# A change to a kernel

A Trainium2 kernel in Tile for eight cores. Each change is traced through the code before it is run; then its result is given, and at the end why.

## The inputs

From the reference program:

~~~python
D_MODEL = 1024
BATCH = 1
SEQ = 1024
DEPTH = 1
CTX_LEN = 256
GRID_W = 64
CHUNK = 128
RET_HEADS = 4
RET_QK_DIM = 128
RET_V_DIM = 128
RET_WIDTH = RET_HEADS * RET_V_DIM
GMLP_GROUPS = 4
GMLP_GROUP_DIM = 128
GMLP_WIDTH = GMLP_GROUPS * GMLP_GROUP_DIM
MIX_WIDTH = RET_WIDTH + GMLP_WIDTH
IN_COLS = 4 * RET_WIDTH + 2 * GMLP_WIDTH
D_FF = 2816
N_MOD = 9
ROPE_BASE = 10000.0
EPS = 1e-6
kernel_name = "hybrid_retention_gmlp_macaron_dit"
_drawn_inputs = setup_float32
def setup_float32(seed: int = 0) -> dict:
    key = jax.random.key(0)
    ks = jax.random.split(key, 20)
    f32 = jnp.float32
    nrm = lambda k, s, sc: jax.random.normal(k, s, f32) * sc
    base_rate = np.log(-np.log(1.0 - 2.0 ** (-5.0 - np.arange(RET_HEADS)))).astype(np.float32)
    ret_decay = jnp.asarray(base_rate)[None, None, :] + nrm(ks[12], (DEPTH, 2, RET_HEADS), 0.05)
    return {
        "x": nrm(ks[0], (BATCH, SEQ, D_MODEL), 1.0),
        "c": nrm(ks[1], (BATCH, D_MODEL), 1.0),
        "ctx": nrm(ks[2], (BATCH, CTX_LEN, D_MODEL), 1.0),
        "c_ctx": nrm(ks[3], (D_MODEL,), 1.0),
        "w_ada": nrm(ks[4], (DEPTH, D_MODEL, N_MOD * D_MODEL), 0.02),
        "b_ada": nrm(ks[5], (DEPTH, N_MOD * D_MODEL), 0.02),
        "norm_g": 1.0 + nrm(ks[6], (DEPTH, 3, D_MODEL), 0.02),
        "ffn1_w1": nrm(ks[7], (DEPTH, D_MODEL, 2 * D_FF), D_MODEL ** -0.5),
        "ffn1_w2": nrm(ks[8], (DEPTH, D_FF, D_MODEL), D_FF ** -0.5),
        "w_in": nrm(ks[9], (DEPTH, D_MODEL, IN_COLS), D_MODEL ** -0.5),
        "ret_decay": ret_decay,
        "gmlp_ws": nrm(ks[10], (DEPTH, GMLP_GROUPS, CHUNK, CHUNK), 0.5 * CHUNK ** -0.5),
        "gmlp_bs": 1.0 + nrm(ks[11], (DEPTH, GMLP_GROUPS, CHUNK), 0.02),
        "w_out": nrm(ks[13], (DEPTH, MIX_WIDTH, D_MODEL), MIX_WIDTH ** -0.5),
        "ffn2_w1": nrm(ks[14], (DEPTH, D_MODEL, 2 * D_FF), D_MODEL ** -0.5),
        "ffn2_w2": nrm(ks[15], (DEPTH, D_FF, D_MODEL), D_FF ** -0.5),
        "final_g": 1.0 + nrm(ks[16], (D_MODEL,), 0.02),
    }
def setup_float32(seed=0):
    import zlib
    import numpy as np
    out = dict(_drawn_inputs(seed))
    spreads = {}
    factors = {}
    for name, (base, spread) in spreads.items():
        noise = np.random.default_rng([zlib.crc32(name.encode()), seed]).standard_normal(out[name].shape)
        drawn = base * np.exp(spread * noise) if base else spread * noise
        out[name] = __import__('jax').numpy.asarray(drawn.astype(out[name].dtype))
    for name, factor in factors.items():
        out[name] = (out[name] * factor).astype(out[name].dtype)
    return out
def setup_inputs():
    return {k: jnp.asarray(v).astype(jnp.bfloat16) for k, v in setup_float32(0).items()}
~~~

## The kernel

This version passes the check below. Parts that the changes do not touch are left out, as marked.

~~~python
import numpy as np
import concourse.tile as tile
from concourse import mybir, bass
from concourse.libnrt import (
    PhysicalAddress,
    TRN2_NUM_CORES_PER_NODE,
    get_dma_mask_from_physical,
    logical_to_physical_core_id,
)
NODE = TRN2_NUM_CORES_PER_NODE
BF = mybir.dt.bfloat16
F32 = mybir.dt.float32
AF = mybir.ActivationFunctionType
OP = mybir.AluOpType
ENG = mybir.EngineType
EPS = 1e-6
# ... lines 17 to 23 stand in the diff
    g = ("core_a", "core_b")
    return {
        "x": (None, g, None),
        "ctx": (None, g, None),
        "ffn1_w2": (None, "hbm", None),
        "ffn2_w2": (None, "hbm", None),
    }
def _tables():
# ... lines 32 to 37 left out
    cs = np.stack([np.cos(ang), -np.sin(ang), np.sin(ang)], 1)
    rope = np.stack([cs, cs * KS], 1).astype(np.float32)
# ... lines 40 to 49 left out
    for jt in (0, 1):
# ... lines 51 to 68 left out
    return dict(
        rope=rope, zx=zx, zc=zc, xi=xi, ej=ej.astype(bf), mk=mk.astype(bf), wt=wt, sel=sel.astype(bf),
        idb=np.eye(128).astype(bf), idf=np.eye(16, dtype=np.float32),
    )
def kernel(tc, ins, outs):
# ... lines 74 to 88 left out
    ):
        V, A, PE, SP, PL = nc.vector, nc.scalar, nc.tensor, nc.sync, nc.gpsimd
        def mm_tile(dtype=F32, w=512):
            return mmp.tile([128, w], dtype, name="mm", tag="mm")
        def tp_tile(dtype=BF, w=512):
            return stp.tile([128, w], dtype, name="tp", tag="tp")
# ... lines 95 to 98 left out
        rowsB2 = act.tile([16, 512], F32, name="rowsB2")
        r1 = [[act.tile([128, 2, w], BF, name=f"r1_{w}_{j}") for j in range(4)] for w in (192, 128)]
        r3 = [[act.tile([128, 4, 128], BF, name=f"r3_{t}_{j}") for j in (0, 1)] for t in (0, 1)]
        rC = [act.tile([128, 512], BF, name=f"rC_{i}") for i in range(3)]
        rS = [act.tile([128, 256], BF, name=f"rS_{i}") for i in range(3)]
        r4 = [[act.tile([128, b - a], BF, name=f"r4_{t}_{a}") for a, b in PIECES[t]] for t in (0, 1)]
# ... lines 105 to 108 left out
        A.dma_start(out=craw[0:8, :], in_=ins["c"][0].rearrange("(k p) -> k p", p=128))
        A.dma_start(out=craw[8:16, :], in_=ins["c_ctx"].rearrange("(k p) -> k p", p=128))
        idb = cst.tile([128, 128], BF, name="idb")
        A.dma_start(out=idb[:], in_=T["idb"][:, :])
        w_ada = ins["w_ada"][0].rearrange("(k p) c -> p k c", p=128)
        wada = [None] * 3
# ... lines 115 to 117 left out
        def load_ada(i, ks=slice(0, 8)):
            n = ada_n[i]
            if wada[i] is None:
                wada[i] = wts.tile([128, 8, 512], BF, name="wada", tag="wada")[:, :, 0:n]
# ... lines 122 to 135 left out
        PL.dma_start(out=graw[:], in_=ins["norm_g"][0].rearrange("n (k p) -> (n k) p", p=128))
        idf = cst.tile([16, 16], F32, name="idf")
        PL.dma_start(out=idf[:], in_=T["idf"][:, :])
# ... lines 139 to 143 left out
        def load(dst, src, after=None):
            i = SP.dma_start(out=dst, in_=src)
            if after is not None:
                tc.add_manual_dep(i.ins, after.ins.name, sync_dep, reason="paced")
        def load_w1(name, c, after=None):
# ... lines 149 to 151 left out
            for side in (0, 1):
# ... lines 153 to 156 left out
                )
                pair.append(w)
            return pair
        def load_w2(name, i, after=None):
            w = slot()[:, 0 : 11 * 256].rearrange("p (k c) -> p k c", k=11)
            load(w, ins[name][0].rearrange("(k p) c -> p k c", p=128)[:, :, i * 256 : (i + 1) * 256], after)
# ... lines 163 to 168 stand in the diff
        V.memset(ones[:], 1.0)
        n_sem = 3 + 8 + 2 + 4 + 5 + 2
        with tc.collective(replica_groups=[list(range(8))], shared_outs=shared, sems=n_sem) as cc:
            sems = list(cc.sems)
            sA, sB1, sB2 = sems[0:3]
            s1, sS, sC, s3, s4, s5 = sems[3:11], sems[11], sems[12], sems[13:17], (sems[17:19], sems[19:22]), sems[22:24]
            def pair_send(dst, src, sem):
                for arm in tc.SwitchCoreId([ENG.Pool], n=NODE):
                    ph = arm.pa.phys
                    pd = PhysicalAddress.from_phys(ph ^ 1)
                    cc.remote_dma(
                        dst, src, remote_sem=sem, pid=pd.pnc, routing_id=pd.rid,
# ... lines 181 to 183 left out
            def warm(n):
                p = tp_tile(F32, 128)
                for _ in range(n):
                    PE.matmul(p[:, 0:128], ones[:], ones[:], start=True, stop=True)
            warm(34)
            csl = cst.tile([16, 128], BF, name="csl")
# ... lines 190 to 194 left out
            mT = cst.tile([128, 72, 2], F32, name="mT")
            def ada_send(i, rows, sem):
                n = ada_n[i]
                ps = mm_tile()
                for k in range(8):
                    PE.matmul(ps[0:2, 0:n], cT[:, k, :], wada[i][:, k, :], start=(k == 0), stop=(k == 7))
                mine = cst.tile([2, 512], F32, name="mine", tag="mine")[:, 0:n]
                ev = V.tensor_tensor(out=mine, in0=ps[0:2, 0:n], in1=brow[i][:], op=OP.add)
                inc = cc.remote_dma_broadcast_einops(rows[:], mine, remote_sem=sem, repeat="R p f -> S (R p) f")
                cc.wait_inc(sem, inc, acquire=[rows[:]])
                return ev
            def ada_recv(i, rows):
                nb = ada_n[i] // 128
                tp = tp_tile(F32, w=nb * 16)
                for j in range(nb):
                    PE.transpose(tp[:, j * 16 : (j + 1) * 16], rows[:, j * 128 : (j + 1) * 128], idf[:])
                b0 = ada_off[i] // 128
                V.tensor_copy(
                    out=mT[:, b0 : b0 + 8 * nb, :].rearrange("p (r j) s -> p j r s", j=nb),
                    in_=tp[:, 0 : nb * 16].rearrange("p (j r s) -> p j r s", j=nb, s=2),
                )
            def acol(name, n, m):
                a = cst.tile([128, 8, 2], F32, name=name)
                V.scalar_tensor_tensor(
                    out=a[:], in0=mT[:, m * 8 : m * 8 + 8, :], scalar=1.0,
# ... lines 220 to 229 stand in the diff
                A.activation(out=z[:], in_=epst[:], func=func)
            def diagonals(r, n):
                ds = []
                for j in range(n):
                    dgt = wrk.tile([128, 128], BF, name="dgt", tag="dgt")
                    V.tensor_scalar(out=dgt[:], in0=idb[:], scalar1=r[:, j : j + 1], scalar2=None, op0=OP.mult)
                    ds.append(dgt)
                return ds
            def spread(items, n, ps=None, eng=None, lo=0):
                ps = ps or mm_tile()
                for dgt, o, w in items:
                    k = w if dgt is not None else 1
                    PE.matmul(ps[:, o : o + w], ones[0:k, :], (ones if dgt is None else dgt)[0:k, 0:w], start=True, stop=True)
                rf = wrk.tile([128, 322], BF, name="rf", tag="rf", bufs=4)
                if eng is None:
                    A.copy(out=rf[:, lo:n], in_=ps[:, lo:n])
                else:
                    eng.tensor_copy(out=rf[:, lo:n], in_=ps[:, lo:n])
                return rf
            ev_mine = ada_send(0, rowsA, sA)
# ... lines 250 to 259 left out
            for j, (tile_, m) in enumerate(((ct, 64), (xt[0], 128), (xt[1], 128))):
                jk = wrk.tile([128, 1024], BF, name="f2k", tag="f2k", bufs=4)
# ... lines 262 to 267 left out
            for d in range(8):
                tp = mm_tile(BF, 320)
# ... lines 270 to 289 left out
            h1 = [act.tile([128, 322], BF, name="hmod", tag=f"h{d}") for d in range(8)]
            for lo, hi, o, c in ((64, 192, 194, 0), (0, 64, 130, 1), (192, 320, 0, 0)):
                for d in range(8):
                    if c:
                        PL.tensor_copy(out=h1[d][:, 128:130], in_=mT[:, d, 0:2])
                    src = xT[d // 2][:, d % 2, lo:hi]
# ... lines 296 to 318 left out
            def decay_steps():
# ... lines 320 to 324 left out
                xiw = cst.tile([128, 2, 2, 256], BF, name="xiw")
                ww = cst.tile([128, 2, 2, 4], F32, name="ww")
                M = [cst.tile([128, 512], BF, name=f"M{hh}") for hh in (0, 1)]
# ... lines 328 to 338 left out
                    arg = wrk.tile([128, 512], F32, name="f2k", tag="f2k", bufs=4)
# ... lines 340 to 362 left out
            def finish():
                while unfinished:
                    unfinished.pop()()
            def act_mul(pg, pu, rf, a, b, parts, hd):
                tg = wrk.tile([128, 322], F32, name="tg", tag="tg", bufs=2)
                V.tensor_tensor(out=tg[:, a:b], in0=pg[:, a:b], in1=rf[:, a:b], op=OP.mult)
                sg = wrk.tile([128, 322], BF, name="sg", tag="sg")
# ... lines 370 to 402 left out
            def run(g):
                for _ in g:
                    pass
# ... lines 406 to 418 left out
            fgr = cst.tile([128, 1024], BF, name="fgr")
# ... lines 420 to 433 left out
            V.tensor_scalar(out=gm2[:], in0=mT[:, 16:24, :], scalar1=0.5, scalar2=None, op0=OP.mult)
            a1 = acol("a1", 1, 4)
            steps = decay_steps()
            next(steps)
            zw, zcw, xiw, M, dg = (tabs[k] for k in ("zw", "zcw", "xiw", "M", "dg"))
            x1 = [act.tile([128, 2, 320], BF, name=f"x1_{j}") for j in range(4)]
            sq1 = [wrk.tile([128, 2, 320], BF, name="sq", tag="sq", bufs=4) for j in range(4)]
            halves = ((0, 192, ((64, 192, 0), (0, 64, 1))), (192, 320, ((192, 320, 0),)))
            snd1 = {}
            def down(half, d):
                lo, hi, parts = halves[half]
                n = hi - lo
                p = mm_tile()
                for k in range(11):
                    PE.matmul(
                        p[:, 0:n], w2a[d // 2][:, k, (d % 2) * 128 : (d % 2 + 1) * 128], hid[k][:, lo:hi],
                        start=(k == 0), stop=(k == 10),
                    )
                j = d // 2
                if d % 2 == 0:
# ... lines 454 to 460 stand in the diff
                    else:
                        ev = A.activation(out=s[:, d % 2, l - lo : h - lo], in_=p[:, l - lo : h - lo], func=AF.Copy, scale=gm2[:, d, c : c + 1])
                if d % 2:
                    pair_send(r1[half][j][:].rearrange("p a w -> p (a w)"), s.rearrange("p a w -> p (a w)"), s1[4 * half + j])
                    if half == 0:
                        own(half, j)
            def own(half, j):
                lo, hi, _ = halves[half]
                V.tensor_tensor(out=x1[j][:, :, lo:hi], in0=xT[j][:, :, lo:hi], in1=snd1[j], op=OP.add)
            def post(half, j):
                lo, hi, _ = halves[half]
                ev = V.tensor_tensor(out=x1[j][:, :, lo:hi], in0=x1[j][:, :, lo:hi], in1=r1[half][j][:], op=OP.add)
                xs = x1[j][:, :, lo:hi]
                if j % 2:
                    V.tensor_tensor(out=sq1[j][:, :, lo:hi], in0=xs, in1=xs, op=OP.mult)
# ... lines 476 to 482 stand in the diff
                n = hi - lo
                def scale(j):
                    V.tensor_tensor(
                        out=u2[j][:, :, lo:hi], in0=x1[j][:, :, lo:hi], in1=rf[:, 0:n].unsqueeze(1).to_broadcast([128, 2, n]), op=OP.mult
                    )
                def shift(j):
                    l, h, c = parts[0]
                    for d in (2 * j, 2 * j + 1):
                        modul(A if d % 2 else V, u2[j][:, d % 2, l:h], h2[d], l, h, a1, 3, d, c)
                scale(0)
                for j in (1, 2, 3):
                    scale(j)
                    shift(j - 1)
                shift(3)
            def norm1_ctx(ds):
                l, h, c = halves[0][2][1]
                for d in ds:
                    modul(V, u2[d // 2][:, d % 2, l:h], h2[d], l, h, a1, 3, d, c)
            def stat1(st, col, lo):
                for d in range(8):
# ... lines 503 to 538 stand in the diff
            def project_ctx(i, w, pc):
                for k in range(8):
                    PE.matmul(pc[0:64, i * 256 : (i + 1) * 256], h2[k][:, 0:64], w[:, k, :], start=(k == 0), stop=(k == 7))
            def ctx_done(pc):
                for e in range(4):
                    hh = e // 2
                    A.activation(
                        out=kzc[:, e], in_=pc[0:64, hh * 128 : (hh + 1) * 128], func=AF.Copy, scale=zcw[:, hh, e % 2 : e % 2 + 1]
                    )
                A.copy(out=vc[:], in_=pc[0:64, 256:512])
            vt, gv, kz, sgt = [], [], [], []
            qkT = act.tile([128, 4, 256], BF, name="qkT", tag="ejF0")
            kr = [act.tile([128, 4, 128], BF, name="kr", tag=f"kp0{t}") for t in (0, 1)]
            def proj_mm(t, p, lo, w):
                for k in range(8):
                    PE.matmul(
                        p[:, lo : lo + 256], h2[k][:, 64 + t * 128 : 192 + t * 128], w[:, k, :], start=(k == 0), stop=(k == 7)
                    )
            def project_kq(t):
                p1 = mm_tile()
# ... lines 559 to 567 left out
            rot = [wrk.tile([128, 4, 2, 64], BF, name="b1k", tag="b1k", bufs=4) for _ in (0, 1)]
            def rotate(t, p1, qk):
# ... lines 570 to 579 left out
                V.tensor_tensor(
                    out=kr[t][:, sl].rearrange("p q f -> p (q f)"), in0=rA[:, sl].rearrange("p q a f -> p (q a f)"),
                    in1=rB[:, sl].rearrange("p q a f -> p (q a f)"), op=OP.add,
                )
                if qk:
                    z = act.tile([128, 4, 128], BF, name="kz", tag=f"kp1{t}")
                    for e in range(4):
                        zs = zw[:, t, e // 2, e % 2 : e % 2 + 1]
                        if e == 3:
                            A.activation(out=z[:, e], in_=kr[t][:, 2 + e // 2], func=AF.Copy, scale=zs)
                        elif e == 0:
                            PL.tensor_scalar(out=z[:, e], in0=kr[t][:, 2 + e // 2], scalar1=zs, scalar2=None, op0=OP.mult)
                        else:
                            V.tensor_scalar(out=z[:, e], in0=kr[t][:, 2 + e // 2], scalar1=zs, scalar2=None, op0=OP.mult)
                    kz.append(z)
            def project_rest(t):
                p3 = mm_tile()
                proj_mm(t, p3, 0, wg)
                proj_mm(t, p3, 256, wvg)
                s = act.tile([128, 256], BF, name="sgt", tag=f"xT{2 + t}")
                g = act.tile([128, 256], F32, name="gv", tag=f"gs0{t}")
# ... lines 601 to 606 stand in the diff
                    PE.transpose(tp[:, q * 128 : (q + 1) * 128], kr[t][:, q, :], idb[:])
                V.tensor_copy(out=qkT[:, :, t * 128 : (t + 1) * 128], in_=tp[:].rearrange("p (q f) -> p q f", q=4))
            def state_send(src, recv, sem):
                for arm in tc.SwitchCoreId([ENG.Pool], n=2 * NODE):
                    ph = arm.pa.phys
                    g = arm.logical % 8 // 2
                    for d in (1, 2, 3):
                        to = ph ^ GROUP_XOR[d]
                        pd = PhysicalAddress.from_phys(to)
                        cc.remote_dma(
                            recv[d - 1][:], src(0 if g ^ d > g else 1), remote_sem=sem, pid=pd.pnc, routing_id=pd.rid,
# ... lines 618 to 622 left out
            project_v(0)
            st1c = st_tile()
            stat1(st1c, 0, 192)
            dgB = diagonals(rsqrt(st1c[:, 0:1], 1), 1)
            pc = mm_tile()
# ... lines 628 to 637 stand in the diff
            rotate(1, pk1, 0)
            STc = act.tile([128, 512], BF, name="STc", tag="xp1")
            pC = mm_tile()
            for e in range(4):
                hs = slice((e // 2) * 128, (e // 2 + 1) * 128)
                PE.matmul(pC[:, e * 128 : (e + 1) * 128], kzc[:, e], vc[:, hs], start=True, stop=True)
# ... lines 644 to 650 stand in the diff
                hs = slice((e // 2) * 128, (e // 2 + 1) * 128)
                o = (e % 2 * 2 + e // 2) * 128
                for t in (0, 1):
                    PE.matmul(pA[:, o : o + 128], kz[t][:, e], vt[t][:, hs], start=(t == 0), stop=(t == 1))
# ... lines 655 to 685 stand in the diff
            for b in (0, 1):
                p = mm_tile()
                for k in range(8):
                    PE.matmul(p[:, 0:256], wu[:, k, b * 128 : (b + 1) * 128], h2[k][:, 64:320], start=(k == 0), stop=(k == 7))
# ... lines 690 to 696 stand in the diff
                for d in range(4):
# ... lines 698 to 711 stand in the diff
                n = mid(2 + t)
                for gg in (0, 1):
                    gs = slice(gg * 128, (gg + 1) * 128)
                    m = 2 * t + gg
                    V.tensor_scalar(
                        out=n[:, gs], in0=gv[t][:, gs], scalar1=mv[:, m, 0:1], scalar2=rv[:, m : m + 1], op0=OP.subtract, op1=OP.mult
                    )
                vn.append(n)
            mixR = [mid(6), mid(7)]
            py, ms = [], []
            for t in (0, 1):
                p = mm_tile()
                for hh in (0, 1):
                    hs = slice(hh * 128, (hh + 1) * 128)
                    for jt in (0, 1):
                        PE.matmul(
                            p[:, hs], sc[hh][:, jt * 256 + t * 128 : jt * 256 + (t + 1) * 128], vt[jt][:, hs],
                            start=(hh == 0 and jt == 0), stop=False,
                        )
                py.append(p)
            for t in (0, 1):
                ts = slice(t * 128, (t + 1) * 128)
                for hh in (0, 1):
                    hs = slice(hh * 128, (hh + 1) * 128)
                    for dr in (0, 1):
                        PE.matmul(py[t][:, hs], qx[:, hh, dr, ts], Sb[:, hh * 2 + dr], start=False, stop=(hh == 1 and dr == 1))
            def readout(t):
                ss = wrk.tile([128, 2], F32, name="ss", tag="ss")
                for hh in (0, 1):
                    jk = wrk.tile([128, 512], BF, name="b1k", tag="b1k", bufs=4)
# ... lines 742 to 748 stand in the diff
                    V.scalar_tensor_tensor(
                        out=m[:, hs], in0=py[t][:, hs], scalar=rr[:, hh : hh + 1], in1=sgt[t][:, hs], op0=OP.mult, op1=OP.mult
                    )
                ms.append(m)
            mix = [None] * 4
            for gg in (0, 1):
                gs = slice(gg * 128, (gg + 1) * 128)
                p = mm_tile()
                o1 = ones[0:1, :]
                PE.matmul(p[:, 0:256], o1, bsr[:, gg].rearrange("o t q -> o (t q)"), start=True, stop=False)
                for t in (0, 1):
                    PE.matmul(p[:, t * 128 : (t + 1) * 128], vn[t][:, gs], wsT[:, gg], start=False, stop=(t == 1))
                if gg == 0:
                    readout(0)
                m = mid(4 + gg)
                V.tensor_tensor(out=m[:], in0=p[:, 0:256], in1=uT[gg][:], op=OP.mult)
                mix[2 + gg] = m
            readout(1)
            ada_recv(2, rowsB2)
# ... lines 768 to 770 left out
            po = {}
            def outproj_mm(t, i, srcs, first, last):
                ts = slice(t * 128, (t + 1) * 128)
                for dd in range(4):
                    d = i * 4 + dd
                    for n, o in enumerate(srcs):
                        PE.matmul(
                            po[t, i][:, dd * 128 : (dd + 1) * 128], wout[o // 2][:, o % 2, d * 128 : (d + 1) * 128], mix[o][:, ts],
                            start=(first and dd == 0 and n == 0), stop=(last and dd == 3 and n == len(srcs) - 1),
                        )
            def outproj_gmlp(t):
                for i in (0, 1):
                    po[t, i] = mm_tile()
                    outproj_mm(t, i, (2, 3), True, False)
            mix[0], mix[1] = mixR
            def flip(t):
                ts = slice(t * 128, (t + 1) * 128)
                tp = tp_tile(w=256)
                for hh in (0, 1):
                    hs = slice(hh * 128, (hh + 1) * 128)
                    PE.transpose(tp[:, hs], ms[t][:, hs], idb[:])
                for hh in (0, 1):
                    V.tensor_copy(out=mixR[hh][:, ts], in_=tp[:, hh * 128 : (hh + 1) * 128])
            x2 = [[act.tile([128, 4, 128], BF, name="x2", tag=f"x2{t}{i}") for i in (0, 1)] for t in (0, 1)]
            ev3 = []
# ... lines 796 to 805 stand in the diff
                    V.tensor_tensor(
                        out=x2[t][i][:, 2 * j : 2 * j + 2], in0=x1[i * 2 + j][:, :, 64 + t * 128 : 192 + t * 128],
                        in1=s[:, 2 * j : 2 * j + 2], op=OP.add,
                    )
            h3 = [act.tile([128, 322], BF, name="hmod", tag=f"h{d}") for d in range(8)]
            sq2 = {}
            def post2(t, i):
                ts = slice(t * 129, t * 129 + 128)
                ev = V.tensor_tensor(out=x2[t][i][:], in0=x2[t][i][:], in1=r3[t][i][:], op=OP.add)
                for dd in range(4):
                    d = i * 4 + dd
                    if dd == 3:
                        A.activation(out=h3[d][:, ts], in_=x2[t][i][:, dd], func=AF.Copy, scale=a2[:, d, 0:1])
                    else:
                        V.tensor_scalar(out=h3[d][:, ts], in0=x2[t][i][:, dd], scalar1=a2[:, d, 0:1], scalar2=None, op0=OP.mult)
                q = wrk.tile([128, 640], BF, name="sq", tag="sq", bufs=4)[:, 0:512].rearrange("p (a w) -> p a w", a=4)
                A.activation(out=q, in_=x2[t][i][:], func=AF.Square)
                sq2[t, i] = q
                return ev
# ... lines 825 to 833 left out
            post2(0, 0)
            outproj(1, 0)
            post2(0, 1)
            outproj(1, 1)
            for i in (0, 1):
                p = st_tile() if i else tp_tile(F32, 512)
                PE.matmul(p[:], sel[:, i, :], rb[:], start=True, stop=True)
                A.copy(out=g8[:, i * 512 : (i + 1) * 512], in_=p[:])
            st2 = st_tile()
            w2b = [load_w2("ffn2_w2", i, ev3[1 if i == 0 else 3]) for i in range(4)]
            hid2 = [act.tile([128, 320], BF, name="hid", tag=f"hid{k}") for k in range(11)]
            rf2 = {}
            SECOND = ((0, 129, ((0, 128, 128, 0),)), (128, 257, ((129, 257, 128, 128),)))
# ... lines 847 to 853 stand in the diff
            def up2(t, first=0, last=11):
                a, z, parts = SECOND[t]
                held = []
                n = 0
                for c, nb in enumerate(CHUNKS):
                    for b in range(nb):
# ... lines 860 to 865 stand in the diff
                                for m, g_, u_ in held:
                                    act_mul(g_, u_, rf2[t], a, z, parts, hid2[m])
                                held.clear()
# ... lines 869 to 919 stand in the diff
                    ph = arm.pa.phys
                    lg_ = arm.logical % 8
                    base = arm.logical - lg_
                    to = logical_to_physical_core_id(base, arm.node_id_4 & 1, trn_type="TRN2")
                    pd = PhysicalAddress.from_phys(to)
                    hp = slice(lg_ % 2 * 64, lg_ % 2 * 64 + 64)
                    cc.remote_dma(
                        G[t][hp, lg_ // 2, :], F[hp, :], remote_sem=s5[t], pid=pd.pnc, routing_id=pd.rid,
                        dma_engine_mask=get_dma_mask_from_physical(ph, to),
                    )
                    if lg_ == 0:
                        cc.wait_inc(s5[t], 96, acquire=[G[t][:, :, :]])
                SP.dma_start(
# ... lines 933 to 973 stand in the diff
~~~

## The check

Each version is built for the chip and then run in the instruction-level simulator with its race detector on. The run must end, and the outputs must be finite and agree with the reference within bounds. A version can fail by a data race, a semaphore race, a deadlock, NaN or inf, wrong values, a read of memory that it has not written, or a refusal by the build. The simulator fills memory that was never written with NaN and refuses most reads of bytes that still belong to an earlier tile. Tile gives a tile its slot at its first write; tiles of one tag take their slots in the order in which the code first writes them, while other ready work may be reordered; a deadlock over slots is found when the kernel is built. The race detector takes semaphore waits and drains, with what follows from them, as order. Queue order serves between TensorE's matmuls and transposes, except in the row-tile case below; on another engine it does not order a compute instruction's write after an earlier compute instruction's read, whatever the distance. It also counts as data races, when nothing orders them, two engines on one PSUM bank and 32-partition quadrant, reads included; two matmuls from different row tiles of one tiling mode into one bank and quadrant; and two Pool instructions in which different Q7 cores both read or both write the same 16 partitions, the cores being counted from each operand's start partition. A wait on an engine's compute instruction covers its earlier compute instructions. Most reads of SBUF or PSUM bytes last written under another tensor's name are refused, padding included.

## Change 1, to the kernel above

~~~diff
--- before.py
+++ after.py
@@ -17,7 +17,7 @@
 KS = 128.0 ** -0.5
 GROUP_XOR = {1: 2, 2: 6, 3: 4}
 CHUNKS = [2, 3, 3, 3]
-PIECES = [((0, 512), (512, 1024)), ((0, 512), (512, 768), (768, 1024))]
+PIECES = [((0, 512), (512, 1024)), ((0, 512), (512, 896), (896, 1024))]
 MAGIC = float(0x5F3759DF)
 I32 = mybir.dt.int32
 def input_shard_spec():
@@ -163,6 +163,8 @@
             return w
         epst = cst.tile([128, 1], F32, name="epst")
         V.memset(epst[:], EPS)
+        eps4 = cst.tile([128, 1], F32, name="eps4")
+        V.memset(eps4[:], 4.0 * EPS)
         oD = cst.tile([128, 1], BF, name="oD")
         V.memset(oD[:], 1.0 / 1024.0)
         ones = cst.tile([128, 128], BF, name="ones")
@@ -220,10 +222,24 @@
                     in1=gT[:, n, :].unsqueeze(2).to_broadcast([128, 8, 2]), op0=OP.add, op1=OP.mult,
                 )
                 return a
-            def rsqrt(src, n, scale=1.0):
+            def rsqrt(src, n, scale=1.0, eps=epst):
                 y = wrk.tile([128, 4], F32, name="qy", tag="qy")[:, 0:n]
-                A.activation(out=y, in_=src, func=AF.Sqrt, bias=epst[:], scale=scale)
+                A.activation(out=y, in_=src, func=AF.Sqrt, bias=eps[:], scale=scale)
                 V.reciprocal(out=y, in_=y)
+                return y
+            def newton_rsqrt(src, scale):
+                x = wrk.tile([128, 1], F32, name="nx", tag="nx")
+                PL.tensor_scalar(out=x[:], in0=src[:], scalar1=scale, scalar2=EPS, op0=OP.mult, op1=OP.add)
+                i = wrk.tile([128, 1], I32, name="ni", tag="ni")
+                PL.tensor_scalar(out=i[:], in0=x[:].bitcast(I32), scalar1=1, scalar2=None, op0=OP.logical_shift_right)
+                y = wrk.tile([128, 1], F32, name="ny", tag="ny")
+                PL.tensor_scalar(out=y[:].bitcast(I32), in0=i[:], scalar1=-1.0, scalar2=MAGIC, op0=OP.mult, op1=OP.add)
+                t = wrk.tile([128, 1], F32, name="nt", tag="nt")
+                for _ in range(4):
+                    PL.tensor_tensor(out=t[:], in0=y[:], in1=y[:], op=OP.mult)
+                    PL.tensor_tensor(out=t[:], in0=t[:], in1=x[:], op=OP.mult)
+                    PL.tensor_scalar(out=t[:], in0=t[:], scalar1=-0.5, scalar2=1.5, op0=OP.mult, op1=OP.add)
+                    PL.tensor_tensor(out=y[:], in0=y[:], in1=t[:], op=OP.mult)
                 return y
             def preload(func):
                 z = wrk.tile([128, 1], F32, name="pre", tag="pre")
@@ -454,7 +470,7 @@
                     snd1[j] = wrk.tile([128, 384], BF, name="snd", tag=f"snd{j}", bufs=1)[:, 0 : 2 * n].rearrange("p (a w) -> p a w", a=2)
                 s = snd1[j]
                 for l, h, c in parts:
-                    if c == 0 and (half == 0 or d % 2):
+                    if (d == 7 or c == 0) and (half == 0 or d % 2):
                         ev = V.tensor_scalar(
                             out=s[:, d % 2, l - lo : h - lo], in0=p[:, l - lo : h - lo], scalar1=gm2[:, d, c : c + 1], scalar2=None, op0=OP.mult
                         )
@@ -476,7 +492,6 @@
                 else:
                     A.activation(out=sq1[j][:, :, lo:hi], in_=xs, func=AF.Square)
                 return ev
-            h2 = [act.tile([128, 322], BF, name="hmod", tag=f"h{d}") for d in range(8)]
             u2 = [act.tile([128, 2, 320], BF, name="u2", tag=f"x2{j // 2}{j % 2}") for j in range(4)]
             def norm1(half, rf):
                 lo, hi, parts = halves[half]
@@ -503,36 +518,44 @@
                     PE.matmul(st[:, col : col + 1], sq1[d // 2][:, d % 2, lo : lo + 128], oD[:], start=(d == 0), stop=(d == 7))
             for d in range(8):
                 down(0, d)
-                next(steps, None)
+                if d < 7:
+                    next(steps, None)
+                if d == 6:
+                    preload(AF.Silu)
                 if d == 5:
                     tp = tp_tile(w=256)
                     for gg in (0, 1):
                         PE.transpose(tp[:, gg * 128 : gg * 128 + 128], wsr[:, gg, :], idb[:])
                     V.tensor_copy(out=wsT[:].rearrange("p g q -> p (g q)"), in_=tp[:, 0:256])
-            run(steps)
-            preload(AF.Silu)
             for c in (1, 2, 3):
                 for b, _ in enumerate(up1(1, c)):
                     n = sum(CHUNKS[1:c]) + b
                     if 2 <= n < 6:
                         post(0, n - 2)
+                    if n == 6:
+                        run(steps)
             finish()
             preload(AF.Sqrt)
             st1 = st_tile()
             stat1(st1, 0, 0)
             stat1(st1, 1, 64)
             dgA = diagonals(rsqrt(st1[:, 0:2], 2), 2)
+            h2 = [act.tile([128, 322], BF, name="hmod", tag=f"h{d}") for d in range(8)]
+            ada_send(2, rowsB2, sB2)
+            rfA = spread(((dgA[0], 0, 64), (dgA[1], 64, 128)), 192)
             for d in range(8):
                 down(1, d)
-                if d == 1:
-                    rfA = spread(((dgA[0], 0, 64), (dgA[1], 64, 128)), 192)
-                if d == 3:
+                if d == 0:
                     norm1(0, rfA)
-                if d in (5, 7):
-                    norm1_ctx(range(4) if d == 5 else range(4, 8))
-            for j in range(4):
-                own(1, j)
-                ev1 = post(1, j)
+                if d in (2, 4, 6):
+                    own(1, d // 2 - 1)
+                if d in (3, 5):
+                    post(1, d // 2 - 1)
+            norm1_ctx(range(0, 4))
+            own(1, 3)
+            post(1, 2)
+            ev1 = post(1, 3)
+            norm1_ctx(range(4, 8))
             w1b = [load_w1("ffn2_w1", c, ev1) for c in (0, 1)]
             kzc = act.tile([64, 4, 128], BF, name="kzc")
             vc = act.tile([64, 256], BF, name="vc")
@@ -601,6 +624,18 @@
                 sgt.append(s)
                 gv.append(g)
                 return p3
+            def gates(t, p3):
+                th = wrk.tile([128, 512], BF, name="b1k", tag="b1k", bufs=4)[:, 0:256]
+                A.activation(out=th, in_=p3[:, 0:256], func=AF.Tanh, scale=0.5)
+                A.activation(out=gv[t][:], in_=p3[:, 256:512], func=AF.Gelu_apprx_tanh)
+                V.scalar_tensor_tensor(out=sgt[t][:], in0=th, scalar=1.0, in1=p3[:, 0:256], op0=OP.add, op1=OP.mult)
+            st6 = wrk.tile([128, 4, 6], F32, name="st6", tag="st6", bufs=1)
+            mv = wrk.tile([128, 4, 2], F32, name="mv", tag="mv", bufs=1)
+            def moments(t):
+                for gg in (0, 1):
+                    V.bn_stats(out=st6[:, 2 * t + gg], in_=gv[t][:, gg * 128 : (gg + 1) * 128])
+                for gg in (0, 1):
+                    V.bn_aggr(out=mv[:, 2 * t + gg], in_=st6[:, 2 * t + gg])
             def transposes(t):
                 tp = tp_tile(w=512)
                 for q in range(4):
@@ -628,10 +663,11 @@
             project_ctx(0, wk, pc)
             rfB = spread(((dgB[0], 0, 128),), 128)
             norm1(1, rfB)
+            preload(AF.Gelu_apprx_tanh)
             rotate(0, pk0, 0)
             project_ctx(1, wv, pc)
             ctx_done(pc)
-            ada_send(2, rowsB2, sB2)
+            gates(0, project_rest(0))
             pk1 = project_kq(1)
             rotate(1, pk1, 1)
             project_v(1)
@@ -644,7 +680,6 @@
             A.copy(out=STc[:], in_=pC[:])
             state_send(lambda dr: STc[:], rC, sC)
             transposes(0)
-            p30 = project_rest(0)
             STx = act.tile([128, 2, 2, 128], BF, name="STx", tag="xp0")
             pA = mm_tile()
             for e in range(4):
@@ -655,31 +690,8 @@
             ev2 = A.copy(out=STx[:].rearrange("p a b f -> p (a b f)"), in_=pA[:])
             w1b += [load_w1("ffn2_w1", c, ev2) for c in (2, 3)]
             state_send(lambda dr: STx[:, dr].rearrange("p b f -> p (b f)"), rS, sS)
-            preload(AF.Silu)
             transposes(1)
-            p31 = project_rest(1)
-            for t, p3 in ((0, p30), (1, p31)):
-                A.activation(out=sgt[t][:], in_=p3[:, 0:256], func=AF.Silu)
-            for t, p3 in ((0, p30), (1, p31)):
-                A.activation(out=gv[t][:], in_=p3[:, 256:512], func=AF.Gelu_apprx_tanh)
-            cs = act.tile([128, 512], BF, name="cs")
-            V.tensor_tensor(out=cs[:], in0=STc[:], in1=rC[0][:], op=OP.add)
-            V.tensor_tensor(out=cs[:], in0=cs[:], in1=rC[1][:], op=OP.add)
-            V.tensor_tensor(out=cs[:], in0=cs[:], in1=rC[2][:], op=OP.add)
-            qx = act.tile([128, 2, 2, 256], BF, name="qx", tag="ejF1")
-            sc = []
-            for hh in (0, 1):
-                p = mm_tile()
-                for jt in (0, 1):
-                    PE.matmul(
-                        p[:, jt * 256 : (jt + 1) * 256], qkT[:, 2 + hh, jt * 128 : (jt + 1) * 128], qkT[:, hh], start=True, stop=True
-                    )
-                s = act.tile([128, 512], BF, name="sc", tag=f"gs1{hh}")
-                V.tensor_tensor(out=s[:], in0=p[:], in1=M[hh][:], op=OP.mult)
-                sc.append(s)
-            for hh in (0, 1):
-                for dr in (0, 1):
-                    PL.tensor_tensor(out=qx[:, hh, dr], in0=qkT[:, hh], in1=xiw[:, hh, dr], op=OP.mult)
+            moments(0)
             def mid(i):
                 return act.tile([128, 256], BF, name="mid", tag=f"hid{i}")
             uT = []
@@ -690,7 +702,27 @@
                 o = mid(b)
                 A.activation(out=o[:], in_=p[:, 0:256], func=AF.Gelu_apprx_tanh)
                 uT.append(o)
+            gates(1, project_rest(1))
             preload(AF.Sqrt)
+            cs = act.tile([128, 512], BF, name="cs")
+            V.tensor_tensor(out=cs[:], in0=STc[:], in1=rC[0][:], op=OP.add)
+            V.tensor_tensor(out=cs[:], in0=cs[:], in1=rC[1][:], op=OP.add)
+            V.tensor_tensor(out=cs[:], in0=cs[:], in1=rC[2][:], op=OP.add)
+            moments(1)
+            qx = act.tile([128, 2, 2, 256], BF, name="qx", tag="ejF1")
+            sc = []
+            for hh in (0, 1):
+                p = mm_tile()
+                for jt in (0, 1):
+                    PE.matmul(
+                        p[:, jt * 256 : (jt + 1) * 256], qkT[:, 2 + hh, jt * 128 : (jt + 1) * 128], qkT[:, hh], start=True, stop=True
+                    )
+                s = act.tile([128, 512], BF, name="sc", tag=f"gs1{hh}")
+                V.tensor_tensor(out=s[:], in0=p[:], in1=M[hh][:], op=OP.mult)
+                sc.append(s)
+            for hh in (0, 1):
+                for dr in (0, 1):
+                    PL.tensor_tensor(out=qx[:, hh, dr], in0=qkT[:, hh], in1=xiw[:, hh, dr], op=OP.mult)
             pS = mm_tile()
             for e in range(4):
                 o = slice(e * 128, (e + 1) * 128)
@@ -698,14 +730,7 @@
                     src = cs[:, o] if d == 0 else rS[d - 1][:, (e // 2) * 128 : (e // 2 + 1) * 128]
                     PE.matmul(pS[:, o], dg[e // 2][:, e % 2 * 4 + d], src, start=(d == 0), stop=(d == 3))
             Sb = act.tile([128, 4, 128], BF, name="Sb")
-            A.copy(out=Sb[:].rearrange("p e f -> p (e f)"), in_=pS[:])
-            st6 = wrk.tile([128, 4, 6], F32, name="st6", tag="st6", bufs=1)
-            mv = wrk.tile([128, 4, 2], F32, name="mv", tag="mv", bufs=1)
-            for t in (0, 1):
-                for gg in (0, 1):
-                    V.bn_stats(out=st6[:, 2 * t + gg], in_=gv[t][:, gg * 128 : (gg + 1) * 128])
-            for n in range(4):
-                V.bn_aggr(out=mv[:, n], in_=st6[:, n])
+            V.tensor_copy(out=Sb[:].rearrange("p e f -> p (e f)"), in_=pS[:])
             rv = rsqrt(mv[:, :, 1], 4)
             vn = []
             for t in (0, 1):
@@ -742,7 +767,7 @@
                     A.activation(
                         out=jk[:, 0:128], in_=py[t][:, hh * 128 : (hh + 1) * 128], func=AF.Square, accum_out=ss[:, hh : hh + 1]
                     )
-                rr = rsqrt(ss[:], 2, 1.0 / 128.0)
+                rr = rsqrt(ss[:], 2, 4.0 / 128.0, eps4)
                 m = mid(8 + t)
                 for hh in (0, 1):
                     hs = slice(hh * 128, (hh + 1) * 128)
@@ -796,10 +821,16 @@
             def outproj(t, i):
                 outproj_mm(t, i, (0, 1), False, True)
                 s = wrk.tile([128, 512], BF, name="b1k", tag="b1k", bufs=4)[:].rearrange("p (a w) -> p a w", a=4)
-                sg = V.tensor_tensor(
-                    out=s, in0=po[t, i][:].rearrange("p (a w) -> p a w", a=4),
-                    in1=mT[:, 40 + 4 * i : 44 + 4 * i, 0:1].to_broadcast([128, 4, 128]), op=OP.mult,
-                )
+                if i == 0:
+                    sg = V.tensor_tensor(
+                        out=s, in0=po[t, i][:].rearrange("p (a w) -> p a w", a=4),
+                        in1=mT[:, 40:44, 0:1].to_broadcast([128, 4, 128]), op=OP.mult,
+                    )
+                else:
+                    for dd in range(4):
+                        sg = A.activation(
+                            out=s[:, dd], in_=po[t, i][:, dd * 128 : (dd + 1) * 128], func=AF.Copy, scale=mT[:, 44 + dd, 0:1]
+                        )
                 ev3.append(sg)
                 pair_send(r3[t][i][:].rearrange("p a w -> p (a w)"), s.rearrange("p a w -> p (a w)"), s3[t * 2 + i])
                 for j in (0, 1):
@@ -847,7 +878,11 @@
             def stat2(t):
                 for d in range(8):
                     PE.matmul(st2[:, t : t + 1], sq2[t, d // 4][:, d % 4], oD[:], start=(d == 0), stop=(d == 7))
-                return diagonals(rsqrt(st2[:, t : t + 1], 1), 1)[0]
+                if t == 0:
+                    return diagonals(rsqrt(st2[:, 0:1], 1), 1)[0]
+                sv = wrk.tile([128, 1], F32, name="sv", tag="sv")
+                V.tensor_copy(out=sv[:], in_=st2[:, 1:2])
+                return diagonals(newton_rsqrt(sv, 1.0), 1)[0]
             def spread2(t, dgt):
                 items = ((dgt, 0, 128), (None, 128, 1)) if t == 0 else ((None, 128, 1), (dgt, 129, 128))
                 rf2[t] = spread(items, 129 if t == 0 else 257, tp_tile(F32, 512), V, 128 * t)
@@ -860,6 +895,7 @@
                         if first <= n < last:
                             pg, pu = mm_tile(), mm_tile()
                             hid_mm(w1b, c, b, 0, h3, a, z, pg)
+                            yield
                             hid_mm(w1b, c, b, 1, h3, a, z, pu)
                             held.append((n, pg, pu))
                             if t in rf2:
@@ -869,51 +905,55 @@
                             yield
                         n += 1
             x2t = {}
-            def flat(t):
-                tp = tp_tile(w=1024)
-                for d in range(8):
-                    PE.transpose(tp[:, d * 128 : (d + 1) * 128], x2[t][d // 4][:, d % 4], idb[:])
-                x2t[t] = act.tile([128, 1024], BF, name="x2t", tag=f"ejF{t}")
-                A.copy(out=x2t[t][:], in_=tp[:])
-            ps4 = {}
+            def flat(t, i):
+                tp = tp_tile(w=512)
+                for d in range(4):
+                    PE.transpose(tp[:, d * 128 : (d + 1) * 128], x2[t][i][:, d], idb[:])
+                if i == 0:
+                    x2t[t] = act.tile([128, 1024], BF, name="x2t", tag=f"ejF{t}")
+                A.copy(out=x2t[t][:, i * 512 : (i + 1) * 512], in_=tp[:])
+            yall = wts.tile([128, 2, 1024], F32, name="yall", tag="wada")
             def down2(t, i):
                 ts = slice(t * 128, (t + 1) * 128)
                 lo, hi = PIECES[t][i]
                 n = hi - lo
                 p = mm_tile()
-                for q in range(lo // 256, hi // 256):
+                for q in range(lo // 256, (hi + 255) // 256):
+                    a, b = max(lo, q * 256), min(hi, q * 256 + 256)
                     for k in range(11):
                         PE.matmul(
-                            p[:, q * 256 - lo : q * 256 - lo + 256], hid2[k][:, ts], w2b[q][:, k],
-                            start=(q * 256 == lo and k == 0), stop=(q * 256 + 256 == hi and k == 10),
+                            p[:, a - lo : b - lo], hid2[k][:, ts], w2b[q][:, k, a - q * 256 : b - q * 256],
+                            start=(a == lo and k == 0), stop=(b == hi and k == 10),
                         )
                 P = act.tile([128, n], BF, name="P", tag=("kp00", "kp01", "kp10", "kp11", "P4")[t * 2 + i])
                 V.tensor_tensor(out=P[:], in0=p[:, 0:n], in1=g8[:, lo:hi], op=OP.mult)
                 pair_send(r4[t][i][:], P[:], s4[t][i])
-                y = wrk.tile([128, 512], F32, name="f2k", tag="f2k", bufs=4)
-                V.tensor_tensor(out=y[:, 0:n], in0=P[:], in1=x2t[t][:, lo:hi], op=OP.add)
-                ps4[t, i] = y
+                V.tensor_tensor(out=yall[:, t, lo:hi], in0=P[:], in1=x2t[t][:, lo:hi], op=OP.add)
             sums = {}
-            yfs = wts.tile([128, 2, 1024], F32, name="yfs", tag="wada")
             def final(t, i):
                 lo, hi = PIECES[t][i]
                 n = hi - lo
                 if i == 0:
                     sums[t] = wrk.tile([128, 4], F32, name="ss4", tag="ss4")
-                ss = sums[t]
-                y = ps4[t, i]
-                V.tensor_tensor(out=y[:, 0:n], in0=y[:, 0:n], in1=r4[t][i][:], op=OP.add)
+                V.tensor_tensor(out=yall[:, t, lo:hi], in0=yall[:, t, lo:hi], in1=r4[t][i][:], op=OP.add)
                 jk = wrk.tile([128, 512], BF, name="b1k", tag="b1k", bufs=4)
-                A.activation(out=jk[:, 0:n], in_=y[:, 0:n], func=AF.Square, accum_out=ss[:, i : i + 1])
-                V.tensor_tensor(out=yfs[:, t, lo:hi], in0=y[:, 0:n], in1=fgr[:, lo:hi], op=OP.mult)
+                A.activation(out=jk[:, 0:n], in_=yall[:, t, lo:hi], func=AF.Square, accum_out=sums[t][:, i : i + 1])
             def final_scale(t):
                 sm = wrk.tile([128, 1], F32, name="sm", tag="sm")
                 V.tensor_reduce(out=sm[:], in_=sums[t][:, 0 : len(PIECES[t])], axis=mybir.AxisListType.X, op=OP.add)
-                return rsqrt(sm[:], 1, 1.0 / 1024.0)
-            def final_out(t, rt):
+                return newton_rsqrt(sm, 1.0 / 1024.0) if t == 0 else rsqrt(sm[:], 1, 1.0 / 1024.0)
+            def gained(t):
+                yf = wrk.tile([128, 512], F32, name="f2k", tag="f2k", bufs=4)
+                PL.tensor_tensor(out=yf[:], in0=yall[:, t, 0:512], in1=fgr[:, 0:512], op=OP.mult)
+                return yf
+            def final_out(t, rt, yf=None):
                 F = act.tile([128, 1024], BF, name="F", tag=f"xp{t}")
-                V.tensor_scalar(out=F[:, 0:640], in0=yfs[:, t, 0:640], scalar1=rt[:, 0:1], scalar2=None, op0=OP.mult)
-                A.activation(out=F[:, 640:1024], in_=yfs[:, t, 640:1024], func=AF.Copy, scale=rt[:, 0:1])
+                for i in (1, 0):
+                    hs = slice(i * 512, i * 512 + 512)
+                    if i == 0 and yf is not None:
+                        A.activation(out=F[:, hs], in_=yf[:], func=AF.Copy, scale=rt[:, 0:1])
+                    else:
+                        V.scalar_tensor_tensor(out=F[:, hs], in0=yall[:, t, hs], scalar=rt[:, 0:1], in1=fgr[:, hs], op0=OP.mult, op1=OP.mult)
                 store(t, F)
             def store(t, F):
                 for arm in tc.SwitchCoreId([ENG.Pool], n=2 * NODE):
@@ -933,41 +973,35 @@
                     out=out[0].rearrange("(g two p) c -> two p g c", two=2, p=128)[t], in_=G[t][:, :, :],
                     cond=(sp_pid == 0), cond_hint=True,
                 )
-            up = up2(0)
-            next(up)
-            dg2 = stat2(0)
-            next(up)
-            spread2(0, dg2)
-            preload(AF.Silu)
-            next(up)
-            post2(1, 0)
-            post2(1, 1)
-            next(up)
-            flat(0)
-            next(up)
-            flat(1)
-            run(up)
+            later = {7: (post2, 1, 0), 10: (post2, 1, 1), 12: (flat, 0, 0), 14: (flat, 0, 1), 16: (flat, 1, 0), 18: (flat, 1, 1)}
+            for n, _ in enumerate(up2(0)):
+                if n == 0:
+                    dg2 = stat2(0)
+                    preload(AF.Silu)
+                elif n == 2:
+                    spread2(0, dg2)
+                elif n == 20:
+                    dg2 = stat2(1)
+                elif n in later:
+                    f, *a = later[n]
+                    f(*a)
+            finish()
+            down2(0, 0)
+            spread2(1, dg2)
+            down2(0, 1)
+            for n, _ in enumerate(up2(1)):
+                if n in (2, 5):
+                    final(0, n // 3)
+                elif n == 7:
+                    rt = final_scale(0)
+                elif n == 13:
+                    final_out(0, rt)
             finish()
             preload(AF.Sqrt)
-            dg2 = stat2(1)
-            down2(0, 0)
-            spread2(1, dg2)
-            preload(AF.Silu)
-            down2(0, 1)
-            for n, _ in enumerate(up2(1)):
-                if n in (1, 2):
-                    final(0, n - 1)
-                elif n == 3:
-                    preload(AF.Sqrt)
-                    rt = final_scale(0)
-                    preload(AF.Silu)
-                elif n == 5:
-                    final_out(0, rt)
-            finish()
-            down2(1, 0)
-            preload(AF.Sqrt)
-            down2(1, 1)
-            down2(1, 2)
             for i in range(3):
-                final(1, i)
-            final_out(1, final_scale(1))
+                down2(1, i)
+            final(1, 0)
+            yf = gained(1)
+            final(1, 1)
+            final(1, 2)
+            final_out(1, final_scale(1), yf)
~~~

### Trace

1. The diff, in order.
- `PIECES[1]` becomes (0,512),(512,896),(896,1024).
- `eps4` is added, [128,1] fp32.
- `rsqrt` gains `eps`; `newton_rsqrt` is new on Pool, with tags nx, ni, ny, nt.
- `down` sends both parts of d=7 to VectorE in half 1.
- The creation of `h2` moves, tags h0 to h7.
- `run(steps)` moves into the up1 loop; `ada_send(2)`, `spread`, `norm1`, `own` and `post` are reordered.
- `gates` and `moments` are new (b1k, st6, mv); `project_rest`, `cs`, `sc` and `qx` move.
- `Sb` is copied by VectorE; `readout` uses scale 4/128 and `eps4`.
- `outproj` uses ScalarE for i=1.
- `stat2(1)` uses Newton; `up2` gets a second yield.
- `flat` is split; `yall` replaces `yfs` and y; `gained` is new and `final_out` changes; the tail loop is new.

2. Do the new pieces cover the columns? The receive tiles `r4[1]` take widths 512, 384, 128 from `PIECES`, and s4 still has 2 and 3 semaphores. In `down2(1,1)`, lo=512, hi=896, q runs 2 to 3: (a,b)=(512,768), then (768,896). Outputs are p[0:256] and p[256:384]; weights are w2b[2][0:256] and w2b[3][0:128]. Start fires at a=512,k=0; stop at b=896,k=10. In `down2(1,2)`, q runs 3 to 3: a=896, b=1024, output p[0:128], weights 128:256, both flags once. Only one `first_mm` per bank opens a group, and the second column range finds clear bits and overwrites, as the Trainium skill's PSUM page describes. The P tags index 2, 3, 4, all present. Indices hold.

3. Is Newton numerically right? `x = src*scale + EPS` is fp32. `i` is x's bits shifted right by one, an int32 tile. Then `i*-1.0 + MAGIC` runs in fp32 near 1e9, so the seed is rounded by some tens of units in its bit pattern, about 1e-5 relative. Four iterations of y(1.5-0.5xy²) remove that. The int32 result is written through `y[:].bitcast(I32)`, later read as `y`, the same tile name. For x near 1 the seed is near 1, so nothing overflows.

4. Are its operands legal? Pool cannot read PSUM. `stat2(1)` first copies `st2[:, 1:2]` to `sv` with VectorE, and `sm` is SBUF. All Pool operands start at partition 0, so each Q7 core stays on its own partitions. The in-place updates of t and y are tracked by tile history. Whether Pool takes `logical_shift_right` on int32 the Trainium skill does not say; no printed line refuses it, and a residual doubt stays.

5. Does the reordered half 1 read what exists? Trip d=2: `own(1,0)` reads `snd1[0]`, filled by d=0 and d=1. d=3: `post(1,0)` reads x1[0][192:320] and r1[1][0]. d=4 and 6 do own 1 and 2; d=5 posts 1. Afterwards own 3, post 2 and post 3 follow; post 3 is odd, so `ev1` is the VectorE add it returned earlier. All sq1 columns exist before `stat1(st1c, 0, 192)`. `norm1(0, rfA)` at d=0 needs columns 0:192, posted at n=2 to 5, and `h2`, assigned above it. The h tags still hold h1 until the up1 matmuls end, which precede in code.

6. Can the snd slots block? Tag `snd{j}` has one buffer. Half 0's tile is read by its send and by `own(0,j)`, both issued in half 0. The half-1 first write waits for these only, so no cycle arises.

7. Does `run(steps)` at n==6 come in time? n is sum(CHUNKS[1:c])+b, reaching 8 if up1 yields per block, as `2 <= n < 6` already requires for four posts. The tables are first consumed in `ctx_done` and `rotate`, far later. The generator's middle lines are left out; its PSUM demand cannot be formed.

8. Are the gates equal to the old ones? (tanh(x/2)+1)·x is 2·silu(x). `readout` now takes 1/sqrt(4·ss/128+4·EPS), half the old factor. The product is the old one. `gates` reads one PSUM bank from ScalarE and VectorE; the Tile dependency tracker serializes same-bank pairs. `th` is SBUF and p3 the single PSUM input of the VectorE instruction. Sound.

9. `moments(0)` fills mv rows 0 and 1, `moments(1)` rows 2 and 3, both before `rsqrt(mv[:, :, 1], 4)`. gv[1] is written in `gates(1, ...)` before `moments(1)`. No row is unwritten.

10. Does `outproj` with i=1 keep the gains? Columns are mT 44+dd, dd=0..3, matching the old 44:48. The ranges of s are fully written before the send, and `sg` is the last ScalarE instruction; a wait on it covers earlier ones.

11. The tail loop. `up2(0)` now yields twice for each of 11 blocks, 0 to 21. At n=2 block 0 is held and block 1's pg is out: four mm tiles, as before when two blocks were held. `spread2(0)` then sets rf2[0]. post2 at 7 and 10 writes h3 columns 129:257, while up2(0) reads 0:129. `stat2(1)` at 20 follows both. flat at 12, 14, 16, 18 fills both halves of x2t before `down2`. Every key is reached.

12. `up2(1)`: n=2 gives final(0,0), n=5 final(0,1), 7 the scale, 13 the store. yall[0] is written by `down2(0,*)` before. Does the Pool wait in core 0's store cycle with the pair sends? Every core issues its t=0 store before its t=1 sends, and that store needs only t=0 exchanges, so the wait ends.

13. yall is [128,2,1024] fp32, 8 KiB, equal to the wada tile of 8·512·2 bytes. Its first write follows `ada_send(2)`, the printed reader. `gained(1)` reads yall[1,0:512] after `final(1,0)` and before any later write there; F's 512:1024 comes from VectorE and 0:512 from ScalarE. Final values are y·rt·g in both orders.

14. Moved `ada_send(2)` waits on Pool for all cores' broadcasts. Those broadcasts depend on weights and cT, not on half-1 exchanges, so no cycle closes.

15. No certain fault follows. The riskiest new access is the Newton Pool read of the second-half statistic, closed by `V.tensor_copy(out=sv[:], in_=st2[:, 1:2])`. The remaining doubts are the Pool integer shift and unprinted slot counts. The forecast is a pass.

Verdict before the run: it passes the check (chance of passing: 75 in 100).

### Result

The version was refused by the build.

~~~text
AssertionError: tensor_scalar on nc.gpsimd: op0=logical_shift_right and op1=bypass must each be one of bypass, add, subtract, mult, max, min, is_equal, is_gt, is_ge, is_le, is_lt, the Pool engine's TENSOR_SCALAR op set (neuron-cc: NCC_IXCG966 "Instruction engine check failed (Pool)"; a bit-vector op pair is a Vector-engine-only form there, NCC_IBIR766). not_equal and the bit-vector ops run on nc.vector.tensor_scalar; divide, pow, mod and abs_max on neither engine's tensor_scalar
~~~

## Trying a fix

Steps 4 and 15 left this open as the doubt over the Pool shift. In `newton_rsqrt` the line writing `i` asks `nc.gpsimd` for op0=logical_shift_right; it names no op1, which gives the message's op1=bypass. A repair must halve the bits with listed ops: mult by -0.5, add `MAGIC`, still on Pool.

~~~diff
--- before.py
+++ after.py
@@ -231,8 +231,6 @@
                 x = wrk.tile([128, 1], F32, name="nx", tag="nx")
                 PL.tensor_scalar(out=x[:], in0=src[:], scalar1=scale, scalar2=EPS, op0=OP.mult, op1=OP.add)
-                i = wrk.tile([128, 1], I32, name="ni", tag="ni")
-                PL.tensor_scalar(out=i[:], in0=x[:].bitcast(I32), scalar1=1, scalar2=None, op0=OP.logical_shift_right)
                 y = wrk.tile([128, 1], F32, name="ny", tag="ny")
-                PL.tensor_scalar(out=y[:].bitcast(I32), in0=i[:], scalar1=-1.0, scalar2=MAGIC, op0=OP.mult, op1=OP.add)
+                PL.tensor_scalar(out=y[:].bitcast(I32), in0=x[:].bitcast(I32), scalar1=-0.5, scalar2=MAGIC, op0=OP.mult, op1=OP.add)
                 t = wrk.tile([128, 1], F32, name="nt", tag="nt")
                 for _ in range(4):
~~~

Every Pool `tensor_scalar` printed now uses only mult and add, and the tile `ni` goes. The seed is still `MAGIC` minus half the bits of `x`, rounded in fp32, and four Newton steps absorb that rounding. The new risk is the conversion of int32 input with a fractional immediate. A larger one is that the refusal came early in the build, so slot deadlocks or races in the reordered code have not yet been tested. Chance of passing: 68 in 100.

The patched version passed the check.

The run confirms that the build takes the seed on Pool and that the reordered rest passes too, though not on a chip. The patch cures the fault and gives up only the exact integer halving. No other printed place needs mending. "Every Pool `tensor_scalar` printed now uses only mult and add" overlooks the bypass beside mult in `rotate`. "Must", with "still on Pool", is too strong: the message allows the shift on `nc.vector`.

## Why change 1 failed

Pool's `tensor_scalar` has a closed list of operations, and both of its operation places are held to it; the message itself is the source. Before the change nothing printed broke the rule: `rsqrt` used a ScalarE square root and a VectorE reciprocal, and the printed Pool `tensor_scalar` in `rotate` multiplies only. `newton_rsqrt` has two call sites, of which `stat2(1)` comes first, at n == 20 of the `up2(0)` loop.

On a chip. The build refuses this version, so no program exists and nothing reaches a chip.

The trace in hindsight. Step 4 reached the exact spot and let it go. It wrote "no printed line refuses it, and a residual doubt stays", and step 15 still forecast a pass. The absence of a refusing line was taken as permission. The printed code gave a warning: this was the only bit-vector operation sent to `PL`. The other printed Pool arithmetic uses mult, or mult with add. The Trainium skill's page on VectorE scalar operands describes raw-bit shifts for the Vector engine, and its GPSIMD page says that the ordinary elementwise path computes in fp32, with one exception, for an exact integer add.

Step 3 worked out the seed's arithmetic as if the shift would run. Its estimate of the fp32 rounding carries over to the patched version, which forms nearly the same seed by a multiplication with -0.5.

Step 11 counts four mm tiles at n=2. Tile gives a slot at the first write, and block 1's `pu` is first written after that yield, so three hold slots at n=2 and the fourth is taken before the first `act_mul`. The old loop called `spread2(0, dg2)` after its second block, with four, and wrote the third block's two before its first `act_mul`, so the peak falls from six to four.

Step 1 places the d=7 change of `down` in half 1. Half 1 has only one part, with c == 0, and d=7 is odd, so that part was on VectorE already; what the new condition moves to VectorE is the c == 1 part of d=7 in half 0.

Step 5 names the right instruction for `ev1` but gives a wrong reason. `post` sets `ev` to its VectorE add before the test on `j % 2`, and returns it for an odd and an even j alike.

Steps 12 and 14 speak of a wait on Pool. `cc.wait_inc` as called here only announces that a semaphore will gain a count and holds no engine; this core's later accesses of `G[t]` and `rowsB2` wait for it. Their conclusion that no cycle closes stands.

To carry over. When a change moves a computation onto Pool, check both operations of each `tensor_scalar` there against the set Pool accepts; a `tensor_scalar` with a logical shift or another bit-vector operation must be on the Vector engine, as the message states.
